# A change to a kernel

A Trainium2 kernel in raw Bass. Each change is traced through the code before it is run; then its result is given, and at the end why.

## The inputs

From the reference program:

~~~python
D_MODEL = 1024
BATCH = 1
SEQ = 512
DEPTH = 1
ATTN_HEADS = 8
ATTN_KV_HEADS = 2
ATTN_HEAD_DIM = 64
Q_PER_KV = ATTN_HEADS // ATTN_KV_HEADS
WINDOW = 128
ATTN_BLOCK = WINDOW
ATTN_WIDTH = ATTN_HEADS * ATTN_HEAD_DIM
KV_WIDTH = ATTN_KV_HEADS * ATTN_HEAD_DIM
HGRN_HEADS = 4
HGRN_KEY_DIM = 128
HGRN_VAL_DIM = 128
HGRN_WIDTH = HGRN_HEADS * HGRN_VAL_DIM
HGRN_KEY_WIDTH = HGRN_HEADS * HGRN_KEY_DIM
HGRN_CHUNK = 32
MIX_WIDTH = ATTN_WIDTH + HGRN_WIDTH
IN_SPLITS = [ATTN_WIDTH, KV_WIDTH, KV_WIDTH, HGRN_KEY_WIDTH, HGRN_KEY_WIDTH, HGRN_WIDTH, HGRN_WIDTH]
IN_WIDTH = sum(IN_SPLITS)
N_GROUPS = 4
EXPERTS_PER_GROUP = 8
N_EXPERTS = N_GROUPS * EXPERTS_PER_GROUP
TOP_K = 2
EXPERT_FF = D_MODEL // 4
NORM_EPS = 1e-6
NEG_INF = -1e30
CTX_LEN = 256
GRID_W = 64
SGU_WIDTH = 1024
SGU_GROUPS = 8
SGU_GROUP_DIM = SGU_WIDTH // SGU_GROUPS
CHUNK = 128
TINY_DIM = 64
ATTN_BLOCK_2 = 128
ROPE_BASE = 10000.0
NA_HEADS = 16
NA_HEAD_DIM = 32
NA_WIDTH = NA_HEADS * NA_HEAD_DIM
def setup_inputs(seed=0):
    out = dict(first_inputs(seed))
    for name, value in second_inputs(seed + 1).items():
        if name != "x":
            out[name + "_2"] = value
    return out
def setup_inputs(seed=0):
    import zlib
    import numpy as np
    out = dict(_drawn_inputs(seed))
    spreads = {}
    factors = {'ln1_pre': 2.955,
     'ln1_post': 3.207,
     'ln2_post': 13.303,
     'attn_out_norm': 3.31,
     'hgrn_lb': 8.0,
     'hgrn_out_norm': 3.701,
     'b_router_group': 8.0,
     'b_router_expert': 3.698,
     'b_in_2': 15.474,
     'sgu_ln_b_2': 82.647,
     'na_rpb_2': 29.793,
     'attn_sinks': 8.0,
     'ctx_2': 25.84,
     'b_ada_2': 3.023,
     'sgu_ln_g_2': 9.554,
     'sgu_b_s_2': 9.303,
     'c_ctx_2': 6.795,
     'tiny_w_o_2': 3.37,
     'b_router_2': 3.001}
    for name, (base, spread) in spreads.items():
        noise = np.random.default_rng([zlib.crc32(name.encode()), seed]).standard_normal(out[name].shape)
        drawn = base * np.exp(spread * noise) if base else spread * noise
        out[name] = __import__('jax').numpy.asarray(drawn.astype(out[name].dtype))
    for name, factor in factors.items():
        out[name] = (out[name] * factor).astype(out[name].dtype)
    return out
~~~

## The kernel

This version passes the check below. Parts that the changes do not touch are left out, as marked.

~~~python
import concourse.bass as bass
from concourse import mybir
from contextlib import ExitStack
F32 = mybir.dt.float32
F32R = mybir.dt.float32r
BF16 = mybir.dt.bfloat16
I32 = mybir.dt.int32
U32 = mybir.dt.uint32
ALU = mybir.AluOpType
ACT = mybir.ActivationFunctionType
AXX = mybir.AxisListType.X
EPS = 1e-6
# ... lines 13 to 86 left out
def build(nc, a, out):
    ctx = ExitStack()
    with ctx:
# ... lines 90 to 2498 left out
        NG = 16
# ... lines 2500 to 2527 left out
        def pool_na(pool, w):
            nb = a["nabias"].rearrange("h q n -> q h n")
            for n in range(NG):
# ... lines 2531 to 2538 left out
                    for k in range(8):
                        j0 = 64 * (7 - k) + 32 * s
                        dst = cut(NBUF[n % 2][at_:at_ + nq, :], 4)
                        pool.dma_start(dst, nb[q0:q0 + nq, 4 * c:4 * c + 4, j0:j0 + 512]).then_inc(*na.up(f"nb{n % 2}", "nb", n, s, k, by=16))
                        at_ += nq
        def pe_scores(pe, w, n):
            c, m = n // 4, n % 4
            bs = [banks.turn(na, ("s", n, r), ("e2", n, r), NS_) for r in range(4)]
            for b in bs:
                for f in b.free:
                    w.wait_ge(*f)
            for r in range(4):
                rs = slice(32 * r, 32 * r + 32)
                if m < MIXED:
                    pe.matmul(bs[r].ap[:, 0:256], queries(rs, c, m), strip(NK[rs, c, :], m),
                              start=True, stop=True, tile_position=(32 * r, 0))
                else:
                    for s in range(2):
                        pe.matmul(bs[r].ap[64 * s:64 * s + 64, 0:256], queries(rs, c, m, s),
                                  strip(NK[rs, c, :], 2 * s), start=True, stop=True, tile_position=(32 * r, 64 * s))
            for r in range(4):
                rs = slice(32 * r, 32 * r + 32)
                if m < MIXED:
                    z = pe.matmul(bs[r].ap[:, 256:512], queries(rs, c, m), NKC[rs, c, :],
                                  start=True, stop=True, tile_position=(32 * r, 0))
                else:
                    for s in range(2):
                        z = pe.matmul(bs[r].ap[64 * s:64 * s + 64, 256:512], queries(rs, c, m, s),
                                      NKC[rs, c, :], start=True, stop=True, tile_position=(32 * r, 64 * s))
                z.then_inc(*na.up("pe", "s", n, r))
        def pe_turns(pe, w, n, rs):
            for r in rs:
                b = banks.turn(na, ("t", n, r), ("pt", n, r), NT_)
                for f in b.free:
                    w.wait_ge(*f)
                w.wait_ge(*na.to("p", n, r))
                for k in range(4):
                    z = pe.transpose(b.ap[:, k * 128:(k + 1) * 128], P8[4 * (n % 2) + r][:, k * 128:(k + 1) * 128], ident)
                z.then_inc(*na.up("pe", "t", n, r))
        def pe_values(pe, w, n):
            c, m = n // 4, n % 4
            b = banks.turn(na, ("o", c), ("ob", c), NO_) if m == 0 else banks.of(na, "o", c)
            if m == 0:
                for f in b.free:
                    w.wait_ge(*f)
            w.wait_ge(*na.to("pt", n, 3))
            w.wait_ge(*na.to("v", 5))
            w.wait_ge(*w2.to("cvout", 14))
            for k in range(4):
                for s in range(2 if m == MIXED and k < 2 else 1):
                    for r in range(4):
                        cs = slice(128 * c + 32 * r, 128 * c + 32 * r + 32)
                        o, pt = b.ap[32 * r:32 * r + 32, :], PT8[4 * (n % 2) + r][:, 128 * k:128 * k + 128]
                        v = NVC[:, k % 2, cs]
                        if m < MIXED:
                            o, pt = natural(o, m), cut(pt, 8)
                            v = V6[STRIP[m] + k][:, cs] if k < 2 else v
                        elif k < 2:
                            o, pt, v = natural(o, m, s), cut(pt[:, 64 * s:64 * s + 64], 8), V6[2 * s + k][:, cs]
                        else:
                            o, pt = both_halves(o), pt.rearrange("p (s k x) -> p s k x", s=2, k=8)
                        z = pe.matmul(o, v, pt, start=k == 0 and s == 0, stop=k == 3, skip_group_check=True,
                                      tile_position=(0, 32 * r))
            z.then_inc(*na.up("pe", "o", n))
        def pe_value_rows(pe, w, gs):
            for g in gs:
                b = banks.turn(na, ("vt", g), ("v", g), NT_)
                for f in b.free:
                    w.wait_ge(*f)
                w.wait_ge(*w2.to("out", 14, 1))
                for c in range(4):
                    z = pe.transpose(b.ap[:, c * 128:(c + 1) * 128], VT[:, c, 128 * g:128 * g + 128], ident)
                z.then_inc(*na.up("pe", "vt", g))
        def pe_na(pe, w):
            NS_[:], NT_[:], NO_[:], NG_[:] = [0, 1, 2, 3], [4, 5], [6], [7]
            w.wait_ge(*w2.to("ckout", 12, 1))
            w.wait_ge(*w2.to("cvout", 14))
            w.wait_ge(*w2.to("out", 12, 1))
            for n in range(NG + 1):
                if n < NG:
# ... lines 2619 to 2639 stand in the diff
        def pe_part(pe, w, n):
            b_, j, step = part(n)
            i, js = 15 + b_, slice(j * 128, (j + 1) * 128)
            if step < 2:
                q = step
                wh, wl = (cut(v, 4) for v in W2S[q])
                b = banks.of(w2, "f", i, j) if q else banks.turn(w2, ("f", i, j), ("out", i, j), NG_)
                if q == 0:
                    for f in b.free:
                        w.wait_ge(*f)
                w.wait_ge(*w2.to("lo", i, q))
                pairs = []
                for k in range(4):
                    pairs += three((wh[:, k, js], wl[:, k, js]), (HP2[0][4 * q + k], HP2[1][4 * q + k]))
                pe_mm(pe, pairs, b.ap, q == 0, q == 1, True).then_inc(*w2.up("pe", "mm" if j else "mm0", i, q))
            else:
                half = step - 2
                s = ring.of(w2, "up", "a", b_)
                wa = cut(s.ap, 8)
                b = banks.of(w2, "ua", b_, j) if half else banks.turn(w2, ("ua", b_, j), ("ma", b_, j), NG_)
                if half == 0:
                    for f in b.free:
                        w.wait_ge(*f)
                w.wait_ge(*s.landed)
                w.wait_ge(*sg.to("oa", 7))
                pe_mm(pe, [(wa[:, k, js], UT[:, k, :]) for k in range(4 * half, 4 * half + 4)], b.ap, half == 0, half == 1, True
                      ).then_inc(*w2.up("pe", *(("up", "a", b_, j) if half else ("up0", b_, j))))
        def act_gate_a(act, w, n):
            b_, j, step = part(n)
            i, c = 15 + b_, 2 * b_ + j
            if step == 1:
                w.wait_ge(*w2.to("mm" if j else "mm0", i, 1))
                w.wait_ge(*ld.to("spill"))
                w.wait_ge(*w2.to("halved"))
                act.activation(MA[:, c, :], banks.of(w2, "f", i, j).ap, ACT.Tanh, scale=0.5, bias=HB8[:, c:c + 1]).then_inc(
                    *w2.up("act", "out", i, j))
        def act_split(act, w, n):
            b_, j, step = part(n)
            if j and step < 2:
                act_hi(act, w, w2, 16 + b_, step, W2S, 2048)
        def dve_gate_a(dve, w, n):
            b_, j, step = part(n)
            c = 2 * b_ + j
            if step == 3:
                w.wait_ge(*w2.to("out", 15 + b_, j))
                w.wait_ge(*w2.to("up", "a", b_, j))
                dve.scalar_tensor_tensor(MA[:, c, :], MA[:, c, :], 1.0, banks.of(w2, "ua", b_, j).ap, ALU.add, ALU.mult).then_inc(
                    *w2.up("dve", "ma", b_, j))
        def dve_split_rest(dve, w, n):
            b_, j, step = part(n)
            if j and step in (1, 2):
                dve_lo(dve, w, w2, 16 + b_, step - 1, W2S, 2048)
        def act_context(act, w, n, r):
            w.wait_ge(*na.to("s", n, r))
            w.wait_ge(*na.to("e1", n, r))
            act.activation(P8[4 * (n % 2) + r][:, 256:512], banks.of(na, "s", n, r).ap[:, 256:512], ACT.Copy, scale=-RS).then_inc(
                *na.up("act", "e2", n, r))
        def act_exponent(act, w, n, r):
            P, st = P8[4 * (n % 2) + r], stN[n % 2]
            w.wait_ge(*na.to("low", n, r))
            act.activation(P, P, ACT.Exp, bias=st[0][:, r:r + 1], scale=-1.0, accum_out=st[1][:, r:r + 1]).then_inc(
                *na.up("act", "exp", n, r))
        def act_turned(act, w, n, r):
            w.wait_ge(*na.to("t", n, r))
            if n >= 2:
                w.wait_ge(*na.to("o", n - 2))
            act.activation(PT8[4 * (n % 2) + r], banks.of(na, "t", n, r).ap, ACT.Copy).then_inc(*na.up("act", "pt", n, r))
        def act_values(act, w, c):
            w.wait_ge(*na.to("o", 4 * c + 3))
            w.wait_ge(*w2.to("vbout"))
            act.activation(OBT[:, c, :], banks.of(na, "o", c).ap, ACT.Identity, bias=VB[:, c:c + 1]).then_inc(*na.up("act", "ob", c))
        def act_na(act, w):
            w.wait_ge(*w2.to("ctx", 14))
            for n in range(NG + 1):
                if n:
                    act_gate_a(act, w, 2 * n - 1)
                for r in range(4 if n < NG else 0):
                    act_context(act, w, n, r)
                if n:
                    act_split(act, w, 2 * n - 1)
                if n >= 2 and (n - 2) % 4 == 3:
                    act_values(act, w, (n - 2) // 4)
                for r in range(4):
                    if n:
                        act_turned(act, w, n - 1, r)
                    if r and n < NG:
                        act_exponent(act, w, n, r - 1)
                if n < NG:
# ... lines 2728 to 2750 left out
        def dve_na(dve, w):
            dve.tensor_scalar(HB8, binc[:, 16:24], 0.5, None, ALU.mult).then_inc(*w2.up("dve", "halved"))
            for n in range(NG):
# ... lines 2754 to 2770 left out
            dve_gate_a(dve, w, 2 * NG - 1)
# ... lines 2772 to 2798 left out
        def dve_gates(dve, w):
            for i in range(4):
                if i < 3:
                    dve_lo2(dve, w, 20 + i)
                for j in range(2):
# ... lines 2804 to 2809 left out
                    w.wait_ge(*na.to("o", NG - 1))
# ... lines 2811 to 2857 left out
        def dve_v2(dve, w):
            w.wait_ge(*na.to("e1", NG - 1, 3))
# ... lines 2860 to 3232 left out
~~~

## The check

Each version is built for the chip and then run in the instruction-level simulator with its race detector on. The run must end, and the outputs must be finite and agree with the reference within bounds. A version can fail by a data race, a semaphore race, a deadlock, NaN or inf, wrong values, a read of memory that it has not written, or a refusal by the build. The simulator fills memory that was never written with NaN and refuses most reads of bytes that still belong to an earlier tile. The race detector takes semaphore waits and drains, with what follows from them, as order. Queue order serves between TensorE's matmuls and transposes, except in the row-tile case below; on another engine it does not order a compute instruction's write after an earlier compute instruction's read, whatever the distance. It also counts as data races, when nothing orders them, two engines on one PSUM bank and 32-partition quadrant, reads included; two matmuls from different row tiles of one tiling mode into one bank and quadrant; and two Pool instructions in which different Q7 cores both read or both write the same 16 partitions, the cores being counted from each operand's start partition. A wait on an engine's compute instruction covers its earlier compute instructions. Most reads of SBUF or PSUM bytes last written under another tensor's name are refused, padding included.

## Change 1, to the kernel above

~~~diff
--- before.py
+++ after.py
@@ -2619,21 +2619,18 @@
                     pe_scores(pe, w, n)
                 if n == 0:
                     pe_value_rows(pe, w, (0, 1, 2, 3))
-                if n >= 2:
-                    pe_values(pe, w, n - 2)
-                if n:
-                    pe_turns(pe, w, n - 1, (0, 1))
                 if n < NG:
                     pe_part(pe, w, 2 * n)
+                    pe_part(pe, w, 2 * n + 1)
                 else:
                     for q in range(2):
                         pe_feat(pe, w, w2, 19, q, (0, 1), W2S, HP2, order=NS_).then_inc(*w2.up("pe", "mm", 19, q))
                 if n:
-                    pe_turns(pe, w, n - 1, (2, 3))
+                    pe_turns(pe, w, n - 1, (0, 1, 2, 3))
                 else:
                     pe_value_rows(pe, w, (4, 5))
-                if n < NG:
-                    pe_part(pe, w, 2 * n + 1)
+                if n >= 2:
+                    pe_values(pe, w, n - 2)
             pe_values(pe, w, NG - 1)
         def part(n):
             return n // 8, n // 4 % 2, n % 4
~~~

### Trace

1. The diff, in order.
 - Hunk part one removes `pe_values(pe, w, n - 2)` and `pe_turns(pe, w, n - 1, (0, 1))` from just after the scores. These touch bank 6 (`NO_`), banks 4 and 5 (`NT_`), and the counts "o" and "t".
 - It adds `pe_part(pe, w, 2 * n + 1)` directly behind `pe_part(pe, w, 2 * n)`; this is bank 7 (`NG_`).
 - `pe_turns(..., (2, 3))` becomes `(0, 1, 2, 3)`, after both parts.
 - The late `pe_part(2n+1)` is replaced by `pe_values(n - 2)`, now last in the trip.
 No operand, shape or tile changes, only the order on TensorE's queue.

2. Parts pulled together. `part(n)` gives `n // 8, n // 4 % 2, n % 4`, so trip 0 runs steps 0 and 1 of (0,0), trip 1 steps 2 and 3, trip 2 steps 0 and 1 of (0,1). Step 0 and step 2 take bank 7 by `banks.turn`; steps 1 and 3 use `banks.of`, so one trip needs one turn. Does the earlier odd part wait on a later TensorE instruction? In trip 1, step 2 needs ("out", 15, 0), made by `act_gate_a(act, w, 1)` at the head of ScalarE trip 1, which waits for `mm0` from TensorE trip 0. That is already issued. Step 1 also waits for "lo"; parts of its VectorE placement are in lines left out. The printed part waits show no loop.

3. First trips of the turns. `pe_value_rows` turns groups 0 to 3 and then 4, 5 through banks 4 and 5 in trip 0. Trip 1 does `pe_turns(0, (0,1,2,3))`, with no `pe_values`. Turns r=2 and r=3 need a bank released by ("pt", 0, 0) or ("pt", 0, 1). ScalarE trip 1 reaches `act_turned(0, 0)` after gate, contexts and split, and `if n >= 2` there tests its own index 0, so no "o" wait. It flows.

4. PT8 reuse. `act_turned` for n waits `na.to("o", n - 2)`. In ScalarE trip 4 that is `act_turned(3, r)` waiting for o(1). TensorE issues `pe_values(1)` at the end of trip 3, before trip 4's turns. That wait is met, even with values moved to the end. Likewise `pe_values(2)` in trip 4 waits for ("pt", 2, 3), made in ScalarE trip 3. Closed.

5. A middle trip, n = 5. ScalarE has one more user of "o": `if n >= 2 and (n - 2) % 4 == 3: act_values(act, w, (n - 2) // 4)`. With n = 5 this is `act_values(0)`, and its first line is `w.wait_ge(*na.to("o", 4 * c + 3))`, that is o(3). It stands before the loop `for r in range(4): if n: act_turned(act, w, n - 1, r)`. So ("pt", 4, 0) comes only after o(3).

6. Where does TensorE produce o(3)? `pe_values(n - 2)` with n = 5, now after `pe_turns(4, (0, 1, 2, 3))`. Can four turns pass without ("pt", 4, 0)? `NT_[:]` is `[4, 5]`, two banks. Turns (4,0) and (4,1) can take them once the turns of n = 3 are copied out in ScalarE trip 4. Turn (4,2) must take a bank holding (4,0) or (4,1), whose release tag is ("pt", 4, 0) or ("pt", 4, 1), and it stops at `for f in b.free: w.wait_ge(*f)`.

7. The cycle: TensorE at turn (4,2) waits for a pt of n = 4; ScalarE at `act_values(0)` waits for o(3); o(3) sits behind turn (4,2) on TensorE's queue. The Trainium skill gives ScalarE a strict FIFO and says MATMULs start and complete in program order, so neither passes its blocked instruction. Only ScalarE's `act_turned` increments "pt". Did the old order avoid it? There `pe_values(3)` preceded every turn of trip 5, so o(3) came first. The new one does not.

8. Remaining places. Trips 9, 13 and the later `act_values` calls repeat the pattern. Trip 16 (n = NG) turns 15 before values(14), and 14 % 4 is 2, so no `act_values` falls there. Bank 6's turn for ("o", 1) at trip 6 is never reached. No new memory access or order between writers appears that would race earlier.

9. Weighing: the circular wait in trip 5 depends on no timing, since two banks cannot hold three unread transposes. No printed line shows an earlier fault. The forecast is a deadlock between TensorE and ScalarE.

Verdict before the run: it deadlocks (chance of passing: 3 in 100).

### Result

The version deadlocked.

~~~text
DeadlockException: Deadlock detected!
simulate(): machine quiescent with 26 timeline(s) still parked — deadlock:
  core 0 I-13630: parked on SemWait { wait: SyncWait { sync_type: semaphore, id: 177, ant_name: Some("na_pe"), wait_mode: sem_ge_imm, wait_value: Some(54), wait_reg: None }, receive_overhead_ns: 8 }
  core 0 I-16513: parked on SemWait { wait: SyncWait { sync_type: semaphore, id: 179, ant_name: Some("na_act"), wait_mode: sem_ge_imm, wait_value: Some(64), wait_reg: None }, receive_overhead_ns: 7 }
[cut]
~~~

## Trying a fix

Step 7 found it: by the printed increments, `na_pe` 54 is o(3), awaited by `act_values(0)`. `na_act` 64 is likely exp(5, 0), stuck behind it; the rest is cut. Moving `act_values` behind the turned copies frees trips 5, 9 and 13 and keeps the new TensorE order.

~~~diff
--- before.py
+++ after.py
@@ -2715,6 +2715,4 @@
                 if n:
                     act_split(act, w, 2 * n - 1)
-                if n >= 2 and (n - 2) % 4 == 3:
-                    act_values(act, w, (n - 2) // 4)
                 for r in range(4):
                     if n:
@@ -2722,4 +2720,6 @@
                     if r and n < NG:
                         act_exponent(act, w, n, r - 1)
+                if n >= 2 and (n - 2) % 4 == 3:
+                    act_values(act, w, (n - 2) // 4)
                 if n < NG:
                     act_exponent(act, w, n, 3)
~~~

In trip 5 the copies of turns (4, 0) to (4, 3) wait only for o(2), so all four turns pass and `pe_values(3)` follows; `act_values(0)` then drains bank 6 before trip 6 takes it again. Counts of "ob", "pt" and "exp" shift, which the named lookups should follow. A left-out early wait for "ob", or a race hidden by the deadlock, remains possible but unlikely. Chance of passing: 88 in 100.

The patched version passed the check.

The run confirms that all trips now end; the patched version was not run on a chip. The patch cures the cycle and keeps the change whole, but `act_values` gives up its place ahead of the turned copies, so on ScalarE's queue the release of bank 6 now stands behind them. The forecast's "wait only for o(2)" is false: `act_turned` also waits for `na.to("t", n, r)`. By the printed increments `na_act` 64 is exp(5, 0), provided that no left-out line increments `na_act` before it; the instruction that waits for it is not printed.

## Why change 1 failed

An instruction may wait only for work that does not stand, on another in-order queue, behind an instruction that needs the waiting one or anything queued after it. The rule comes from the code's waits and from the Trainium skill's queues: ScalarE is strict FIFO and MATMULs keep program order. Before the change, the place of `pe_values` ahead of the trip's first turns protected `act_values`. A chip would hang too (not run).

The trace in hindsight. The forecast of a deadlock was right. Steps 5 to 7 decided it. Step 4 holds: o(1) and o(2) are issued at the ends of trips 3 and 4. Step 8 holds on the pattern at trips 9 and 13, but its further "later `act_values` calls" are not in the printed loop: after trip 5 it calls `act_values` only in trips 9 and 13. Step 2 left the placement of "lo" open because its VectorE lines are left out; the patched version keeps the two parts of a trip together and passes.

To carry over. When instructions are reordered on one in-order queue, compare the number of buffers a group needs with the number its pool holds, and check whether the engine that frees them first waits for something now queued behind that group.
